# A change to a kernel

A Trainium2 kernel in raw Bass. Each change is traced through the code before it is run; then its result is given, and at the end why.

## The inputs

From the reference program:

~~~python
D_MODEL = 1024
BATCH = 1
SEQ = 512
DEPTH = 2
DEC_BATCH = 8
DEC_SEQ = 8
PAST_LEN = 4096
PAGE_SIZE = 128
N_MIXERS = 2
N_MLSTM = (DEPTH + 1) // 2
N_S5 = DEPTH // 2
M_HEADS = 8
QK_DIM = D_MODEL // 2
V_DIM = D_MODEL
DK = QK_DIM // M_HEADS
DV = V_DIM // M_HEADS
MLSTM_CHUNK = 64
IN_COLS = 2 * QK_DIM + 2 * V_DIM + 2 * M_HEADS
S5_GROUP = 16
S5_GROUPS = D_MODEL // S5_GROUP
S5_STATE = 64
DT_MIN = 0.001
DT_MAX = 0.1
D_FF = 4 * D_MODEL
EPS = 1e-6
kernel_name = "mlstm_s5_hybrid_decode_step"
~~~

The reference program's inputs, by name, type and shape:

~~~text
x_prompt: float32 [1, 512, 1024]
x_sample: float32 [8, 8, 1024]
state_mlstm_C: float32 [1, 8, 8, 64, 128]
state_mlstm_n: float32 [1, 8, 8, 64]
state_mlstm_m: float32 [1, 8, 8]
state_s5_re: float32 [1, 8, 64, 64]
state_s5_im: float32 [1, 8, 64, 64]
norm_mix_g: float32 [2, 1024]
norm_ffn_g: float32 [2, 1024]
norm_final_g: float32 [1024]
mlstm_w_in: float32 [1, 1024, 3088]
mlstm_b_i: float32 [1, 8]
mlstm_b_f: float32 [1, 8]
mlstm_head_norm_g: float32 [1, 1024]
mlstm_w_out: float32 [1, 1024, 1024]
s5_lambda_re: float32 [1, 64, 64]
s5_lambda_im: float32 [1, 64, 64]
s5_log_dt: float32 [1, 64]
s5_b_re: float32 [1, 64, 64, 16]
s5_b_im: float32 [1, 64, 64, 16]
s5_c_re: float32 [1, 64, 16, 64]
s5_c_im: float32 [1, 64, 16, 64]
s5_d: float32 [1, 1024]
s5_w_glu: float32 [1, 1024, 2048]
ffn_w_up: float32 [2, 1024, 4096]
ffn_w_down: float32 [2, 4096, 1024]
~~~

## The kernel

This version passes the check below. Parts that the changes do not touch are left out, as marked.

~~~python
from contextlib import ExitStack
import numpy as np
import concourse.bass as bass
from concourse import mybir
ALU = mybir.AluOpType
ACT = mybir.ActivationFunctionType
F32 = mybir.dt.float32
F32R = mybir.dt.float32r
P = 128
D = 1024
KT = D // P
B = 8
T = 8
TS = B * T
L = 512
N = TS + L
HN = N // 2
COLS = N // T
# ... lines 19 to 24 left out
FF = 4
G = 64
GC = 16
SP = 64
GP = G // 2
# ... lines 30 to 37 left out
I_FFN = (33, 113)
I_GLU = 97
HID0 = (8, 48)
N_SLABS = 177
V_MIX0, V_MIX1, V_FFN0, V_FFN1, V_FIN, V_HEAD, V_SKIP = range(7)
def build(nc, x_prompt, x_sample, st_C, st_n, st_m, st_re, st_im, g_mix, g_ffn, g_fin, w_in, b_i, b_f,
          g_head, w_out, lam_re, lam_im, log_dt, b_re, b_im, c_re, c_im, s5_d, w_glu, w_up, w_down,
          y_prompt, y_sample, p_C, p_n, p_m, p_re, p_im, s_C, s_n, s_m, s_re, s_im):
# ... lines 46 to 51 stand in the diff
    slab_up = [w_up[l].rearrange("(k p) c -> p k c", p=P) for l in range(2)]
    slab_down = [w_down[l].rearrange("(f k p) c -> p f k c", p=P, k=KT) for l in range(2)]
    ctx = ExitStack()
    with ctx:
        def sb(name, shape, dt=F32, stack=None):
            return (stack or ctx).enter_context(nc.sbuf_tensor(name, shape, dt))
# ... lines 58 to 62 left out
        acc = sb("acc", [P, N])
        sqb = sb("sqb", [P, N])
        ident = sb("ident", [P, P])
# ... lines 66 to 69 left out
        cT = sb("cT", [P, 2, GP, GC])
# ... lines 71 to 74 left out
        gs = sb("gs", [8, 32])
# ... lines 76 to 81 left out
        with ExitStack() as late_taps:
            late = sb("late", [P, 2, KT, N], stack=late_taps)
# ... lines 84 to 111 left out
        with ExitStack() as s5_mem:
            EC = sb("EC", [P, GP, SP], stack=s5_mem)
            ES = sb("ES", [P, GP, SP], stack=s5_mem)
            bb = sb("bb", [P, 2, GP, GC], stack=s5_mem)
            PW = sb("PW", [P, 3, T + 1, GP], stack=s5_mem)
            CA = sb("CA", [P, 2, GP, T + 1, GC], stack=s5_mem)
            CT = CA[:].rearrange("p r g j c -> p (r g j c)")
            srow = sb("srow", [P, 4, P], stack=s5_mem)
            prow = sb("prow", [2 * GP, P], stack=s5_mem)
            h0 = sb("h0", [P, 2, B, GP], stack=s5_mem)
            with ExitStack() as ffn_mem:
                rbuf = sb("rbuf", [P, N], stack=ffn_mem)
                tbuf = sb("tbuf", [P, N], stack=ffn_mem)
                qbuf = sb("qbuf", [P, N], stack=ffn_mem)
                braw = sb("braw", [P, 2, GP, GC], stack=ffn_mem)
                braw_row = braw[:, 1].rearrange("p g c -> p (g c)")
                dsel = braw_row[:, 96:112]
                dterm = braw[:, 0, 0:KT, :]
# ... lines 130 to 137 stand in the diff
                hP = sb("hP", [P, 2, GP], stack=s5_run)
                R2 = sb("R2", [P, COLS], stack=s5_run)
            with ExitStack() as glu_mem:
                gbuf = sb("gbuf", [P, N], stack=glu_mem)
                sbuf = sb("sbuf", [P, N], stack=glu_mem)
# ... lines 143 to 151 left out
        with ExitStack() as s5_a:
            U2 = sb("U2", [P, G, COLS], stack=s5_a)
            with ExitStack() as un_mem:
                unat = sb("unat", [P, KT, N], stack=un_mem)
            GT = sb("GT", [P, 2, 8, P], stack=s5_a)
            MT = sb("MT", [P, 2, 8, P], stack=s5_a)
            hN = sb("hN", [P, 2, B, GP], stack=s5_a)
# ... lines 159 to 165 stand in the diff
        with ExitStack() as fin_mem:
            xf = sb("xf", [P, KT, N], stack=fin_mem)
            ybuf = sb("ybuf", [P, NB, D], stack=fin_mem)
        finished = [ys] + [ybuf[:, i] for i in range(NB)]
        ps = ctx.enter_context(nc.psum_tensor("ps", [P, 8, 512], F32))
# ... lines 171 to 178 left out
        def sems(names):
            return [ctx.enter_context(nc.semaphore(n)) for n in names.split()]
        (x_in, vec_in, lam_in, craw_in, nrow_in, gate_in, b_in, st5_in) = sems(
            "x_in vec_in lam_in craw_in nrow_in gate_in b_in st5_in")
        (dve_step, act_step, pool_step) = sems(
            "dve_step act_step pool_step")
        (const_done, xt_done, x_ready, vec_pe, vec_ready, lam_pe, lam_act, lam_dve, craw_pe, craw_ready) = sems(
            "const_done xt_done x_ready vec_pe vec_ready lam_pe lam_act lam_dve craw_pe craw_ready")
        (whi_done, w_ready, slab_done) = sems(
            "whi_done w_ready slab_done")
        (sq_done, sq0_done, sq7_done, acc_done, xhi_done, xg_ready, stat_done, rms_done, R_ready) = sems(
            "sq_done sq0_done sq7_done acc_done xhi_done xg_ready stat_done rms_done R_ready")
        (scaled, squared, hhi_done, hid_ready) = sems(
            "scaled squared hhi_done hid_ready")
        (gate_pe, gate_act, am_ready, q4_clear, q4_ready, m_ready, dec_rhs, tk_pe, ex_ready) = sems(
            "gate_pe gate_act am_ready q4_clear q4_ready m_ready dec_rhs tk_pe ex_ready")
        (att_const, kv_done, kv_act, kv_dve, osig_act, osig_ready, us_done, us_arg, us_exp, es_ready) = sems(
            "att_const kv_done kv_act kv_dve osig_act osig_ready us_done us_arg us_exp es_ready")
        (u_done, s_done, exp_done, p_done, p_masked) = sems(
            "u_done s_done exp_done p_done p_masked")
        (qblk_ready, ncol_ready, pv_done, ot_act, ot_ready, ssq_done, ms_ready, rstd_ready, htok_ready,
         ht_done, hf_ready) = sems(
            "qblk_ready ncol_ready pv_done ot_act ot_ready ssq_done ms_ready rstd_ready htok_ready ht_done "
            "hf_ready")
        (kws_ready, upa_done, upb_done, cb_done, c_new, n_pe, n_rows) = sems(
            "kws_ready upa_done upb_done cb_done c_new n_pe n_rows")
        (bb_done, pool_pre, taps_done, kt_act, taps_set, taps_out, h0_act) = sems(
# ... lines 206 to 220 stand in the diff
            def link(self, ins):
                self.n += 1
                ins.then_inc(self.own, 1)
                self.eng.wait_ge(self.own, self.n)
        def load_slab(sp, base, j, src):
# ... lines 226 to 228 left out
            sp.dma_start(raw[:, s], src).then_inc(raw_in[s], 16)
        def split_hi(act, base, j):
# ... lines 231 to 233 left out
            act.wait_ge(raw_in[s], 16 * (base // 2 + 1) + 16 * j)
            nc.scalar.activation(whi[:, s], raw[:, s], ACT.Copy).then_inc(whi_done, 1)
        def split_lo(dve, base, j):
            s = base % 2
            dve.wait_ge(whi_done, base + 1 + 2 * j)
            nc.vector.tensor_tensor(wlo[:, s], raw[:, s], whi[:, s].bitcast(F32),
                                    ALU.subtract).then_inc(w_ready, 1)
        def product(pe, base, j, rhs, ready=None, ks=range(KT)):
            s = base % 2
            hi, lo = rhs
            if 0 in ks:
                pe.wait_ge(w_ready, base + 1 + 2 * j)
                if base >= 2:
                    pe.wait_ge(ps_free[s], base // 2 + j)
            for k in ks:
                if ready:
                    pe.wait_ge(ready[0], ready[1] + k + 1)
                for n, (w, a) in enumerate(((whi, hi), (whi, lo), (wlo, hi))):
                    for c in range(2):
                        last = nc.tensor.matmul(ps[:, 2 * s + c, 0:HN], w[:, s, k, :],
                                                a[:, k, c * HN:(c + 1) * HN],
                                                start=(k == 0 and n == 0), stop=(k == KT - 1 and n == 2))
            if KT - 1 in ks:
                last.then_inc(slab_done, 1)
# ... lines 258 to 276 left out
        def wait_x(eng, stage, q, j=0):
            if stage == 0:
                eng.wait_ge(x_ready, q + 1)
            else:
                base, step = X_SLABS[stage]
                base += step * q
                eng.wait_ge(ps_free[base % 2], base // 2 + 1 + step * j)
# ... lines 284 to 288 left out
        def prep_lo(dve, k, n, v):
            dve.wait_ge(xhi_done, KT * n + 1 + k)
            nc.vector.scalar_tensor_tensor(tile(xg_lo, k), tile(x, k), gain(v, k), tile(xg_hi, k).bitcast(F32),
                                           ALU.mult, ALU.subtract).then_inc(xg_ready, 1)
        sq0 = (sqb[:], qkvo[:, 23])
        ACC0 = (0, 8, 16, 23, 31, 38)
        def square_sums(pool, stage):
            n0 = ACC0[stage]
            if stage:
                wait_x(pool, stage, 0)
                nc.gpsimd.tensor_tensor(acc[:], x[:, 0], x[:, 0], ALU.mult).then_inc(acc_done, 1)
            for k in range(1, ACC0[stage + 1] - n0):
                pool.wait_ge(acc_done, n0 + k)
                if stage:
                    wait_x(pool, stage, k)
                    nc.gpsimd.tensor_tensor(sqb[:], x[:, k], x[:, k], ALU.mult).then_inc(sq_done, 1)
                    pool.wait_ge(sq_done, n0 - KT - (stage - 1) + k)
                    sq = sqb[:]
                else:
                    pool.wait_ge(sq0_done, k)
                    sq = sq0[k % 2]
                nc.gpsimd.tensor_tensor(acc[:], acc[:], sq, ALU.add).then_inc(acc_done, 1)
# ... lines 311 to 317 stand in the diff
        OFF = [0, 512, 1024, 896]
        block = ctx.enter_context(nc.Block())
        @block.sync
        def _(sp):
# ... lines 322 to 330 left out
            with nc.allow_non_contiguous_dma(reason="80 numbers"):
                sp.dma_start(gs[:, M0:M0 + B], st_m[0].rearrange("b h -> h b")).then_inc(gate_in, 16)
                sp.dma_start(gs[:, BI:BI + 1], b_i.rearrange("a h -> h a")).then_inc(gate_in, 16)
                sp.dma_start(gs[:, BF:BF + 1], b_f.rearrange("a h -> h a")).then_inc(gate_in, 16)
# ... lines 335 to 347 left out
            def load_state(h):
# ... lines 349 to 351 left out
                else:
                    sp.wait_ge(c_out[s], 16 * 3 * (h // 2))
                for b2 in range(2):
                    sp.dma_start(Cst[b2 * DK:(b2 + 1) * DK, s, :, 0:DV],
                                 st_C[0, b2::2, h].rearrange("b d e -> d b e")).then_inc(c_in[s], 16)
# ... lines 357 to 359 left out
            with nc.allow_non_contiguous_dma(reason="72 numbers"):
                sp.dma_start(s_m[0].rearrange("b h -> h b"), gs[:, MPT:MPT + B]).then_inc(out_done, 16)
                sp.dma_start(p_m[0].rearrange("b h -> h b"), gs[:, MPT + B:MPT + B + 1]).then_inc(out_done, 16)
            for h in range(H):
                s = h % 2
                sp.wait_ge(c_new, h + 1)
                for b2 in range(2):
                    sp.dma_start(s_C[0, b2::2, h].rearrange("b d e -> d b e"),
                                 Cst[b2 * DK:(b2 + 1) * DK, s, :, 0:DV]).then_inc(c_out[s], 16)
                sp.dma_start(p_C[0, 0, h], CP[:, s, :]).then_inc(c_out[s], 16)
# ... lines 370 to 378 left out
            def ffn_loads(l):
                up, down = I_FFN[l], I_FFN[l] + 8
# ... lines 381 to 395 left out
                with sp.Fori(0, 4) as j:
                    for q in range(2):
                        load_slab(sp, down + 48 + q, j, slab_down[l][:, FF - 1, :, bass.ds(q * P + j * (2 * P), P)])
            sp.wait_ge(out_done, 16 * 11)
            for s in range(2):
                sp.wait_ge(c_out[s], 16 * 3 * 4)
            for ri, a in enumerate((b_re, b_im)):
                for g2 in range(2):
                    sp.dma_start(braw[g2 * SP:(g2 + 1) * SP, ri],
                                 a[0].rearrange("(a b) p c -> b p a c", b=2)[g2]).then_inc(b_in, 16)
            for hf in range(2):
                for ri, a in enumerate((st_re, st_im)):
                    sp.dma_start(srow[:, 2 * ri + hf, :],
# ... lines 409 to 427 stand in the diff
                    sp.wait_ge(taps_set, 1)
                    sp.dma_start(d_taps.rearrange("(k p) c -> p k c", p=P), ktap[:]).then_inc(taps_out, 16)
            load_u(1)
            def load_taps(k):
                s = k % 2
                if 2 <= k < KT - 2:
                    sp.wait_ge(sy_done, k - 1)
                for i in range(T):
                    sp.dma_start(taps_of[k][i * GC:(i + 1) * GC],
                                 d_taps[k * P:(k + 1) * P, i * GC:i * GC + P].rearrange("(g c) m -> c g m", c=GC)).then_inc(mt_in[s] if k < KT - 2 else late_in[s], 16)
# ... lines 438 to 443 stand in the diff
            def fetch_y(n):
                sp.wait_ge(y2_out[n % 2], 16 * T * (n // 2 + 1))
                for k in groups[n]:
                    if k >= 2:
                        sp.wait_ge(gel_done, k - 1)
                    if k == 1:
                        sp.wait_ge(r2_pe, 1)
                    sp.dma_start(yn[k % 2], d_y[k * P:(k + 1) * P].rearrange("p t b -> p (t b)")).then_inc(yn_in[k % 2], 16)
            for n, group in enumerate(groups):
# ... lines 453 to 458 stand in the diff
                    sp.dma_start(d_y[first * P:(last + 1) * P].rearrange("(g c) t b -> t c g b", c=GC)[i],
                                 U2[i * GC:(i + 1) * GC, 8 * first:8 * last + 8, :]).then_inc(y2_out[n % 2], 16)
                fetch_y(n)
            for i in range(2):
                load_slab(sp, I_GLU + 2 + i, 0, slab_glu[:, :, P + D * (1 - i):2 * P + D * (1 - i)])
            sp.wait_ge(ssend_rows, 1)
            for hf in range(2):
                for ri, a in enumerate((s_re, s_im)):
                    sp.dma_start(a[0].rearrange("b (a g) p -> (b a) (g p)", g=2)[hf * P:(hf + 1) * P],
                                 srow[:, 2 * ri + hf, :]).then_inc(out_done, 16)
            for ri, a in enumerate((p_re, p_im)):
                sp.dma_start(a[0, 0].rearrange("(a g) p -> a (g p)", g=2), prow[ri * GP:(ri + 1) * GP, :]).then_inc(out_done, 16)
# ... lines 471 to 481 left out
            sp.wait_ge(c_out[0], 16 * 3 * 4)
            sp.wait_ge(c_out[1], 16 * 3 * 4)
        @block.gpsimd
        def _(pool):
# ... lines 486 to 517 left out
            for h in range(H):
                nc.gpsimd.tensor_scalar(qkvo[:, 16 + h], qkvo[:, 16 + h], 1.0, 0.5, ALU.add, ALU.mult).then_inc(osig_ready, 1)
# ... lines 520 to 527 left out
            def n_column(h):
                pool.wait_ge(c_in[h % 2], 32 * (h // 2 + 1))
# ... lines 530 to 532 left out
            nc.gpsimd.tensor_tensor(es, es, Msk[:].unsqueeze(1).to_broadcast([TS, H, TS]), ALU.mult).then_inc(es_ready, 1)
# ... lines 534 to 545 left out
            def keys(h):
# ... lines 547 to 554 left out
                nc.gpsimd.tensor_tensor(Kblk[:, s], Kws[0:TS, s, 0, :].unsqueeze(1).to_broadcast([TS, B, DK]),
                                        MB[:].unsqueeze(2).to_broadcast([TS, B, DK]), ALU.mult).then_inc(kws_ready, 1)
# ... lines 557 to 583 left out
            for s in range(2):
                pool.wait_ge(c_out[s], 16 * 3 * 4)
            pool.wait_ge(hid_ready, 8)
# ... lines 587 to 590 left out
            while n < SP:
                step = [t[:, :, n - 1:n].to_broadcast([P, GP, n]) for t in (EC, ES)]
                tmp = [CT[:, i * GP * 32:i * GP * 32 + GP * n].rearrange("p (g c) -> p g c", c=n) for i in range(2)]
# ... lines 594 to 599 left out
            for m in (1, 2, 4):
                step = [PW[:, i, m:m + 1, :].to_broadcast([P, m, GP]) for i in range(2)]
                tmp = [ptmp[:, i, 0:m * GP].rearrange("p (m g) -> p m g", m=m) for i in range(2)]
# ... lines 603 to 606 left out
            tmp = [ptmp[:, i, 0:GP * GC].rearrange("p (g c) -> p g c", g=GP) for i in range(2)]
# ... lines 608 to 610 left out
            own.link(nc.gpsimd.tensor_tensor(dsel, braw_row[:, 64:80], braw_row[:, 80:96], ALU.add))
            own.link(nc.gpsimd.tensor_tensor(dterm, dsel.unsqueeze(1).to_broadcast([P, KT, GC]),
                                             vec[:, V_SKIP, :].unsqueeze(2).to_broadcast([P, KT, GC]), ALU.mult))
            for k in range(KT):
                g = slice(4 * k, 4 * k + 4)
                c = [cT[:, ri, g, :].unsqueeze(2).to_broadcast([P, 4, T + 1, GC]) for ri in range(2)]
                a = [PW[:, v, :, g].rearrange("p j g -> p g j").unsqueeze(3).to_broadcast([P, 4, T + 1, GC]) for v in range(3)]
                tmp = [ptmp[:, i].rearrange("p (g j c) -> p g j c", g=4, c=GC) for i in range(2)]
                t = nc.gpsimd.tensor_tensor
                t(tmp[0], c[0], a[0], ALU.mult)
                own.link(t(tmp[1], c[1], a[1], ALU.mult))
                own.link(t(CA[:, 0, g], tmp[0], tmp[1], ALU.subtract))
# ... lines 623 to 628 stand in the diff
            for g2 in range(2):
                hf = slice(g2 * SP, (g2 + 1) * SP)
# ... lines 631 to 672 stand in the diff
                last = nc.gpsimd.tensor_tensor(hN[:, ri], hN[:, ri], tmp[2 + ri], ALU.add)
                if not ri:
                    own.link(last)
            last.then_inc(pool_pre, 1)
            pool.wait_ge(pool_pre, 1)
# ... lines 678 to 680 left out
        def _(act):
# ... lines 682 to 699 left out
            for k in range(KT):
                prep_hi(act, k, 0, 0, 0, V_MIX0)
                if k == 0:
                    nc.scalar.activation(acc[:], x[:, 0], ACT.Square).then_inc(acc_done, 1)
# ... lines 704 to 720 left out
            nc.scalar.activation(gs[:, DEC:DEC + B], gs[:, DEC:DEC + B], ACT.Exp).then_inc(gate_act, 1)
# ... lines 722 to 732 left out
            nc.scalar.activation(dcy[DK:P], ps[DK:P, 6, 0:64].rearrange("p (h b c) -> p h b c", h=H, c=2)[:, :, :, 1],
                                 ACT.Copy).then_inc(ex_ready, 1)
            act.wait_ge(ps_free[0], 12)
            act.wait_ge(ps_free[1], 11)
# ... lines 737 to 739 left out
            act.wait_ge(ps_free[1], 12)
            act.wait_ge(ps_free[0], 13)
            nc.scalar.activation(qkvo[:, 22:24, :], qkvo[:, 22:24, :], ACT.Tanh, scale=0.5).then_inc(osig_act, 1)
            for i in range(0, 12, 2):
                act.wait_ge(kv_done, i + 1)
                r = 2 * (i % 4)
                if i < 4:
                    nc.scalar.activation(Ktok[:, 1:5, i, :], ps[:, r, :].rearrange("p (i c) -> p i c", i=NB), ACT.Copy)
                    nc.scalar.activation(Ktok[0:TS, 0, i, :], ps[0:TS, r + 1, 0:P], ACT.Copy).then_inc(kv_act, 1)
                else:
                    nc.scalar.activation(Vtok[:, 1:5, i - 4, 0:DV], ps[:, r, :].rearrange("p (i c) -> p i c", i=NB), ACT.Copy)
                    nc.scalar.activation(Vtok[0:TS, 0, i - 4, 0:DV], ps[0:TS, r + 1, 0:P], ACT.Copy).then_inc(kv_act, 1)
# ... lines 752 to 760 left out
            def head_hi(h):
                act.wait_ge(hf_ready, h + 1)
                nc.scalar.activation(hid_hi[:, h], qkvo[:, 16 + h], ACT.Copy).then_inc(hhi_done, 1)
# ... lines 764 to 766 left out
            for h in range(H + 1):
# ... lines 768 to 776 left out
                if h < H:
# ... lines 778 to 782 left out
                    nc.scalar.activation(Is[:], ps[0:TS, 5, 2 * E1:3 * E1], ACT.Copy, scale=EX[0:TS, 0, 64 + h:65 + h]).then_inc(ot_act, 1)
# ... lines 784 to 787 left out
            nc.scalar.activation(TK[0:H, 1, 0:DK], ps[0:H, 7, 0:DK], ACT.Copy).then_inc(n_rows, 1)
            with act.Fori(0, 4) as j:
# ... lines 790 to 792 left out
            def up_act(base, j, e, n, first=False):
                s = base % 2
                act.wait_ge(slab_done, base + 1 + 2 * j)
                nc.scalar.activation(halves(rbuf[:]), slab_ps(s), ACT.Relu).then_inc(ps_free[s], 1)
                split_hi(act, base + 2, j)
                if first:
                    rms(act, 1 + n)
                act.wait_ge(scaled, 32 * n + 1 + e)
# ... lines 801 to 815 stand in the diff
                    up_act(base, j, e, l, first)
                    nc.scalar.activation(tile(hid_hi, k), qbuf[:], ACT.Copy).then_inc(hhi_done, 1)
                for e in range(2):
                    tile_up(up + e, 0, e, e, e == 0)
# ... lines 820 to 832 stand in the diff
                    act.wait_ge(taps_done, 1)
                    nc.scalar.activation(h0[:].rearrange("p r b g -> p (r b g)"), ps[:, 4, :], ACT.Copy).then_inc(h0_act, 1)
                    for r in range(2):
# ... lines 836 to 843 stand in the diff
                    for q in range(2):
                        split_hi(act, down + 50 + q, j)
            act.wait_ge(out_done, 16 * 11)
            for s in range(2):
                act.wait_ge(c_out[s], 16 * 3 * 4)
            ffn_act(0)
            def gelu(k):
                act.wait_ge(yn_in[k % 2], 16 * (k // 2 + 1))
                act.wait_ge(hid_ready, HID0[1] - KT + k)
                nc.scalar.activation(blocks(yv[:]), steps(yn[k % 2]), ACT.Gelu_apprx_tanh).then_inc(gel_done, 1)
                act.wait_ge(gel_done, k + 1)
                if k >= KT - 2:
                    act.wait_ge(sy_done, KT)
                nc.scalar.activation(hid_hi[:, k], yv[:], ACT.Copy).then_inc(hhi_done, 1)
# ... lines 858 to 865 stand in the diff
                    nc.scalar.activation(U2[:, 8 * k:8 * k + 8, :].rearrange("p (q a) b -> p a q b", a=2),
                                         ps[:, 6:8, 0:4 * COLS].rearrange("p a (q b) -> p a q b", q=4),
                                         ACT.Copy).then_inc(yev_ready, 1)
                for k in GELUS.get(i, ()):
                    gelu(k)
            act.wait_ge(ssend_pe, 1)
            nc.scalar.activation(srow[:].rearrange("p a b -> p (a b)"), ps[:, 4, :], ACT.Copy)
            nc.scalar.activation(prow[:], ps[0:2 * GP, 5, 0:P], ACT.Copy).then_inc(ssend_rows, 1)
            with act.Fori(0, 4) as j:
                for q in range(2):
# ... lines 876 to 878 left out
                    act.wait_ge(ps_free[0], I_GLU // 2 + 1 + q + 2 * j)
                    nc.scalar.activation(halves(gbuf[:]), slab_ps(1), ACT.Tanh, scale=0.5).then_inc(ps_free[1], 1)
# ... lines 881 to 890 left out
            for i in range(5):
                n = TS if i == 0 else P
                act.wait_ge(yt_done, i + 1)
                nc.scalar.activation(finished[i][:, 0:512], ps[0:n, YB[i], :], ACT.Copy, scale=fin[0:n, i:i + 1]).then_inc(y_act, 1)
        @block.vector
        def _(dve):
# ... lines 897 to 928 left out
            def scale_in(base, j, t):
                s = base % 2
                dve.wait_ge(slab_done, base + 1 + 2 * j)
                V.tensor_tensor(halves(tile(qkvo, t)), slab_ps(s), halves(R[:]), ALU.mult).then_inc(ps_free[s], 1)
# ... lines 933 to 974 left out
            V.tensor_tensor(gs[:, DEC:DEC + B], u[:, T - 1:TS:T], gs[:, M0:M0 + B], ALU.add).then_inc(m_ready, 1)
            V.tensor_copy(Q4[96:104, 0:TS], gw[:, GT1, 0:TS]).then_inc(q4_ready, 1)
            def c_columns(ri):
                dve.wait_ge(craw_pe, ri + 1)
                for g2 in range(2):
                    hf = slice(g2 * SP, (g2 + 1) * SP)
# ... lines 981 to 1020 left out
            V.tensor_tensor(gw[:, LF, 0:64].rearrange("k (h b) -> k h b", h=H),
                            ident[0:8, 0:8].unsqueeze(2).to_broadcast([8, H, B]),
                            gs[:, DEC:DEC + B].unsqueeze(1).to_broadcast([8, H, B]), ALU.mult).then_inc(dec_rhs, 1)
# ... lines 1024 to 1056 left out
            def states_b(h):
                dve.wait_ge(upb_done, h + 1)
                if h >= 2:
                    dve.wait_ge(c_out[h % 2], 16 * 3 * (h // 2))
# ... lines 1061 to 1070 left out
            def gated_lo(h):
                dve.wait_ge(hhi_done, h + 1)
                V.tensor_tensor(hid_lo[:, h], qkvo[:, 16 + h], hid_hi[:, h].bitcast(F32), ALU.subtract).then_inc(hid_ready, 1)
            dve.wait_ge(us_done, 1)
            V.tensor_tensor(Es.rearrange("s (h t) -> s h t", h=H), ps[0:TS, 7, :].rearrange("s (h t) -> s h t", h=H),
                            TK[0:TS, 0, 0:H].unsqueeze(2).to_broadcast([TS, H, TS]), ALU.add).then_inc(us_arg, 1)
# ... lines 1077 to 1080 left out
            def head_norm(h):
# ... lines 1082 to 1087 left out
                V.tensor_scalar(st5[:, 4, :], st5[:, 3, :], 1.0 / DV, EPS, ALU.mult, ALU.add).then_inc(ms_ready, 1)
# ... lines 1089 to 1093 left out
            for h in range(H + 1):
# ... lines 1095 to 1104 left out
                if h < H:
                    dve.wait_ge(ot_act, h + 1)
                    V.tensor_tensor(OT[0:TS, 0, :], ps[0:TS, 5, E1:2 * E1], Is[:], ALU.add).then_inc(ot_ready, 1)
# ... lines 1108 to 1110 left out
            def add_down(base, j, m):
                s = base % 2
                dve.wait_ge(slab_done, base + 1 + 2 * j)
                V.tensor_tensor(halves(tile(x, m)), halves(tile(x, m)), slab_ps(s), ALU.add).then_inc(ps_free[s], 1)
# ... lines 1115 to 1119 left out
            def ffn_dve(l):
                up, down = I_FFN[l], I_FFN[l] + 8
                def tile_up(base, j, e, k, first=False):
                    s = base % 2
                    if first:
                        split_lo(dve, base + 2, j)
                        inv_rms(dve, 1 + l)
                    dve.wait_ge(ps_free[s], base // 2 + 1 + j)
                    V.tensor_tensor(tbuf[:], rbuf[:], R[:], ALU.mult).then_inc(scaled, 1)
                    if not first:
                        split_lo(dve, base + 2, j)
                    dve.wait_ge(hhi_done, HID0[l] + 1 + e)
                    V.tensor_tensor(tile(hid_lo, k), qbuf[:], tile(hid_hi, k).bitcast(F32),
                                    ALU.subtract).then_inc(hid_ready, 1)
# ... lines 1134 to 1167 left out
            def normalised(k):
                dve.wait_ge(u2_in[k // 4], 16 * T)
                u = U2[:, 8 * k:8 * k + 8, :]
                V.tensor_tensor(u, u, R2[:].unsqueeze(1).to_broadcast([P, 8, COLS]), ALU.mult).then_inc(un_ready, 1)
            normalised(0)
            normalised(1)
            def states(k):
# ... lines 1175 to 1179 left out
                dve.wait_ge(v_done, k + 1)
# ... lines 1181 to 1184 left out
                if k == 0:
                    dve.wait_ge(u_out, 16 * KT)
                own.link(V.tensor_copy(hN[:, :, :, g].rearrange("p r b g -> p r g b"), v0))
                V.tensor_tensor(rot[:, 0], rot[:, 0], rot[:, 1], ALU.add)
                V.tensor_tensor(rot[:, 2], rot[:, 2], rot[:, 3], ALU.subtract).then_inc(h_ready, 1)
                dve.wait_ge(h_ready, k + 1)
# ... lines 1191 to 1197 left out
                if k >= 2:
                    dve.wait_ge(sy_done, k - 1)
# ... lines 1200 to 1202 left out
                V.tensor_copy(hP[:, :, g], Hst[:, s, :, :, COLS]).then_inc(hst_ready, 1)
            def gelu_lo(k):
                dve.wait_ge(hhi_done, HID0[1] - KT + 1 + k)
                V.tensor_tensor(hid_lo[:, k], yv[:], hid_hi[:, k].bitcast(F32), ALU.subtract).then_inc(hid_ready, 1)
            dve.wait_ge(s5_set, 1)
# ... lines 1208 to 1214 left out
            with dve.Fori(0, 4) as j:
                for q in range(2):
                    base = I_GLU + 2 * q
                    split_lo(dve, base + 2, 2 * j)
                    dve.wait_ge(ps_free[1], base // 2 + 1 + 2 * j)
                    V.tensor_scalar(sbuf[:], gbuf[:], 1.0, 0.5, ALU.add, ALU.mult).then_inc(sig_done, 1)
# ... lines 1221 to 1226 left out
                    V.tensor_tensor(tile(x, k), tile(x, k), tb2[:], ALU.add).then_inc(ps_free[0], 1)
# ... lines 1228 to 1239 left out
        def _(pe):
            pe.wait_ge(const_done, 1)
            pe.wait_ge(vec_in, 16 * 5)
            nc.tensor.transpose(ps[:, 4, 0:56], vrow[:], ident[0:56, 0:56]).then_inc(vec_pe, 1)
            pe.wait_ge(nrow_in, 16 * 8)
            nc.tensor.transpose(ps[:, 7, 0:32], nrow[:], ident[0:32, 0:32]).then_inc(vec_pe, 1)
            pe.wait_ge(x_in, 16 * 5)
            for k in range(KT):
# ... lines 1248 to 1252 left out
                nc.tensor.transpose(ps[:, r + 1, 0:TS], xtok[0:TS, 0, k * P:(k + 1) * P],
                                    ident[0:TS, 0:TS]).then_inc(xt_done, 1)
            pe.wait_ge(x_ready, KT - 1)
            pe.wait_ge(const_done, 2)
            xg, hid = (xg_hi, xg_lo), (hid_hi, hid_lo)
# ... lines 1258 to 1301 left out
            pe.wait_ge(ps_free[0], 13)
            pe.wait_ge(ps_free[1], 12)
            pe.wait_ge(ex_ready, 2)
            for i in range(12):
# ... lines 1306 to 1313 left out
                nc.tensor.transpose(ps[0:TS, r + 1, 0:P], qkvo[:, 4 + i, 0:TS], ident[:]).then_inc(kv_done, 1)
# ... lines 1315 to 1331 left out
            def heads_out(h):
# ... lines 1333 to 1338 left out
                nc.tensor.transpose(ps[:, 7, 448:512], Htok[0:TS, 0, :], ident[0:TS, 0:TS]).then_inc(ht_done, 1)
# ... lines 1340 to 1403 left out
            nc.tensor.transpose(ps[0:H, 7, 0:DK], nP[:], ident[0:DK, 0:DK]).then_inc(n_pe, 1)
            for i in range(2):
                product(pe, I_OUT + i, 0, hid, (hid_ready, 0), (KT - 1,))
            with pe.Fori(0, 3) as j:
                for q in range(2):
                    product(pe, 27 + q, j, hid)
            def taps():
                pe.wait_ge(bb_done, 1)
                for k in range(KT):
                    for q in range(4):
                        g = 4 * k + q
                        for ri in range(2):
                            last = nc.tensor.matmul(ps[32 * q:32 * q + 32, 6 + k // 4, k % 4 * P:(k % 4 + 1) * P],
                                                    bblk[:, ri, g].rearrange("p a c -> p (a c)"),
                                                    CA[:, ri, g, 0:T, :].rearrange("p j c -> p (j c)"),
                                                    start=(ri == 0), stop=(ri == 1))
                pe.wait_ge(st5_in, 64)
# ... lines 1421 to 1435 stand in the diff
                product(pe, up, 0, xg, (xg_ready, KT * (1 + l)))
                stats(pe, 1 + 2 * l)
                product(pe, up + 1, 0, xg)
# ... lines 1439 to 1464 stand in the diff
                for q in range(4):
# ... lines 1466 to 1472 stand in the diff
                s = k % 2
                pe.wait_ge(hst_ready, k + 1)
                if k < KT - 2:
                    pe.wait_ge(mt_in[s], 16 * T * (k // 2 + 1))
                else:
                    pe.wait_ge(late_in[s], 16 * T)
                if k:
                    pe.wait_ge(yev_ready, k)
                for q in range(4):
                    o = [ps[:, 6 + g2, q * COLS:(q + 1) * COLS] for g2 in range(2)]
                    for g2 in range(2):
                        nc.tensor.matmul(o[g2], taps_of[k][:, 2 * q + g2, :], U2[:, 8 * k + 2 * q + g2, :], start=True, stop=False)
                    for ri in range(2):
                        for g2 in range(2):
                            st = slice(g2 * SP, (g2 + 1) * SP)
                            last = nc.tensor.matmul(o[g2], CA[st, ri, 4 * k + q, 1:T + 1, :].rearrange("p j c -> p (j c)"),
                                                    Hst[st, s, ri, q, 0:COLS], start=False, stop=(ri == 1))
                last.then_inc(sy_done, 1)
            pe.wait_ge(ps_free[0], I_GLU // 2 + 1)
            pe.wait_ge(ps_free[1], I_GLU // 2)
# ... lines 1493 to 1511 stand in the diff
                    answers(i - 1)
            pe.wait_ge(pool_pre, 1)
            for i in range(4):
                nc.tensor.transpose(ps[:, 4, i * P:(i + 1) * P], hN[:, i // 2].rearrange("p b g -> p (b g)")[:, i % 2 * P:(i % 2 + 1) * P], ident[:])
            nc.tensor.transpose(ps[0:2 * GP, 5, 0:P], hP[:].rearrange("p r g -> p (r g)"), ident[:]).then_inc(ssend_pe, 1)
            for ks in (range(KT - 1), (KT - 1,)):
                for i in range(2):
                    product(pe, I_GLU + i, 0, hid, (hid_ready, HID0[1] - KT), ks)
            with pe.Fori(0, 7) as j:
                for q in range(2):
                    product(pe, I_GLU + 2 + q, j, hid)
# ... lines 1523 to 1526 left out
            for c in range(0, N, 64):
                hf, i = (0, 0) if c == 0 else ((c - TS) // 64 % 2, 1 + (c - TS) // P)
# ... lines 1529 to 1533 left out
            pe.wait_ge(ps_free[0], N_SLABS // 2 + 1)
            pe.wait_ge(ps_free[1], N_SLABS // 2)
# ... lines 1536 to 1564 left out
~~~

## The check

Each version is built for the chip and then run in the instruction-level simulator with its race detector on. The run must end, and the outputs must be finite and agree with the reference within bounds. A version can fail by a data race, a semaphore race, a deadlock, NaN or inf, wrong values, a read of memory that it has not written, or a refusal by the build. The simulator fills memory that was never written with NaN and refuses most reads of bytes that still belong to an earlier tile.

## Change 1, to the kernel above

~~~diff
--- before.py
+++ after.py
@@ -46,6 +46,7 @@
     d_taps = nc.dram_tensor("d_taps", (D, TAPS), F32, kind="Internal").ap()
     d_u = nc.dram_tensor("d_u", (D, T, COLS), F32, kind="Internal").ap()
     d_y = nc.dram_tensor("d_y", (D, T, COLS), F32, kind="Internal").ap()
+    d_gain = nc.dram_tensor("d_gain", (KT, 2, P, 4 * P), F32, kind="Internal").ap()
     slab_in = w_in[0].rearrange("(k p) c -> p k c", p=P)
     slab_out = w_out[0].rearrange("(k p) c -> p k c", p=P)
     slab_glu = w_glu[0].rearrange("(k p) c -> p k c", p=P)
@@ -130,8 +131,6 @@
                 ptmp = sb("ptmp", [P, 2, N], stack=ffn_mem)
             rowsel = ptmp[:, 0, 0:11 * GC]
             with ExitStack() as s5_run:
-                GS = sb("GS", [P, 2, 4, T * GC], stack=s5_run)
-                gtmp = sb("gtmp", [P, 4, T * GC], stack=s5_run)
                 rot = sb("rot", [P, 4, 4, SP], stack=s5_run)
                 rho = sb("rho", [P, 4, SP], stack=s5_run)
                 Hst = sb("Hst", [P, 2, 2, 4, COLS + 1], stack=s5_run)
@@ -159,7 +158,14 @@
         yn, yv = (sqb[:], R[:]), acc
         taps_of = [MT[:, k % 2] for k in range(KT - 2)] + [
             late[:, i, KT - 2:KT].rearrange("p a n -> p (a n)")[:, 0:8 * P].rearrange("p (g m) -> p g m", g=8) for i in range(2)]
-        gains_by = (GS[:], cT[:].rearrange("p r (q j) c -> p r q (j c)", q=4))
+        gains_by = (ptmp[:].rearrange("p r n -> p (r n)")[:, 0:2 * 4 * P].rearrange("p (r q c) -> p r q c", r=2, q=4),
+                    cT[:].rearrange("p r (q j) c -> p r q (j c)", q=4))
+        gtmp = braw_row.rearrange("p (q c) -> p q c", q=4)
+        staged = (acc[:, 0:4 * P], sqb[:, 0:4 * P])
+        GT_LATE = {2: (0, 2), 3: (1, 2), 4: (0, 4), 5: (1, 4)}
+        gains_of = [GT[:, k % 2] if k not in GT_LATE else
+                    late[:, GT_LATE[k][0], GT_LATE[k][1]:GT_LATE[k][1] + 2].rearrange("p a n -> p (a n)")[:, 0:8 * P]
+                    .rearrange("p (g m) -> p g m", g=8) for k in range(KT)]
         with ExitStack() as taps_mem:
             bblk = sb("bblk", [P, 2, GP, 2, GC], stack=taps_mem)
             ktap = sb("ktap", [P, KT, TAPS], stack=taps_mem)
@@ -206,15 +212,15 @@
             "bb_done pool_pre taps_done kt_act taps_set taps_out h0_act")
         (u_ready, u_out, row_sel, r2_pe, r2_act, r2_ready, un_ready) = sems(
             "u_ready u_out row_sel r2_pe r2_act r2_ready un_ready")
-        (s5_set, gs_ready, gt_done, gt_ready, v_done, h_ready, hst_ready, sy_done, yev_ready, gel_done) = sems(
-            "s5_set gs_ready gt_done gt_ready v_done h_ready hst_ready sy_done yev_ready gel_done")
+        (s5_set, gs_ready, gt_done, gt_staged, gt_out, v_done, h_ready, hst_ready, sy_done, yev_ready, gel_done) = sems(
+            "s5_set gs_ready gt_done gt_staged gt_out v_done h_ready hst_ready sy_done yev_ready gel_done")
         (ssend_pe, ssend_rows, sig_done, glu_done) = sems(
             "ssend_pe ssend_rows sig_done glu_done")
         (fin_pe, fin_act, fin_ready, xf_ready, yt_done, y_act, y_dve, y_out, out_done) = sems(
             "fin_pe fin_act fin_ready xf_ready yt_done y_act y_dve y_out out_done")
-        raw_in, ps_free, c_in, c_out, u2_in, mt_in, late_in, yn_in, y2_out = (
+        raw_in, ps_free, c_in, c_out, u2_in, mt_in, late_in, yn_in, y2_out, gt_in, gt_late = (
             [ctx.enter_context(nc.semaphore(f"{n}{s}")) for s in range(2)]
-            for n in ("raw_in", "ps_free", "c_in", "c_out", "u2_in", "mt_in", "late_in", "yn_in", "y2_out"))
+            for n in ("raw_in", "ps_free", "c_in", "c_out", "u2_in", "mt_in", "late_in", "yn_in", "y2_out", "gt_in", "gt_late"))
         class Steps:
             def __init__(self, eng, own):
                 self.eng, self.own, self.n = eng, own, 0
@@ -311,7 +317,6 @@
         def last_squares(dve, stage):
             wait_x(dve, stage, KT - 1)
             nc.vector.tensor_tensor(R[:], x[:, KT - 1], x[:, KT - 1], ALU.mult).then_inc(sq7_done, 1)
-        GB = (6, 2, 0, 2, 0, 2, 0, 2)
         GELUS = {4: (0,), 5: (1,), 6: (2,), 7: (3, 4), 8: (5,), 9: (6,), 10: (7,)}
         GELU_LOS = {4: (0,), 5: (1,), 7: (2, 3, 4), 8: (5,), 9: (6,), 10: (7,)}
         YB = (0, 2, 6, 0, 2)
@@ -409,19 +414,33 @@
                                  a[0].rearrange("b (a g) p -> (b a) (g p)", g=2)[hf * P:(hf + 1) * P]).then_inc(st5_in, 16)
             ffn_loads(0)
             def load_u(half):
-                sp.wait_ge(u_out, 16 * 4 * (half + 1))
+                sp.wait_ge(u_out, 16 * (KT if half else 5))
                 g = slice(half * G // 2, (half + 1) * G // 2)
                 for i in range(T):
                     sp.dma_start(U2[i * GC:(i + 1) * GC, g, :],
                                  d_u.rearrange("(g c) t b -> t c g b", c=GC)[T - 1 - i, :, g]).then_inc(u2_in[half], 16)
+            def load_gains(k):
+                if k in GT_LATE:
+                    landed = gt_late[k % 2]
+                else:
+                    landed = gt_in[k % 2]
+                    if k < 2:
+                        sp.wait_ge(u_out, 16 * 5)
+                        sp.wait_ge(gt_out, 16 * 2 * KT)
+                    else:
+                        sp.wait_ge(v_done, k - 5)
+                sp.dma_start(gains_of[k].rearrange("p (r q) c -> p r (q c)", r=2),
+                             d_gain[k].rearrange("r p c -> p r c")).then_inc(landed, 16)
             for k in range(KT):
                 if k < 6:
                     load_slab(sp, I_FFN[0] + 58 + k, 0, slab_down[0][:, FF - 1, :, (k + 2) * P:(k + 3) * P])
                 else:
                     load_slab(sp, I_GLU + k - 6, 0, slab_glu[:, :, D * (7 - k):D * (7 - k) + P])
-                if k == 4:
+                if k == 5:
                     sp.wait_ge(taps_out, 16)
                     load_u(0)
+                    load_gains(0)
+                    load_gains(1)
                 sp.wait_ge(u_ready, k + 1)
                 sp.dma_start(d_u[k * P:(k + 1) * P].rearrange("p t b -> p (t b)"), unat[:, k]).then_inc(u_out, 16)
                 if k == 3:
@@ -438,6 +457,8 @@
             load_taps(0)
             load_taps(1)
             sp.wait_ge(slab_done, I_GLU)
+            for k in GT_LATE:
+                load_gains(k)
             load_taps(KT - 2)
             load_taps(KT - 1)
             groups = ((0, 1), (2, 3), (4,), (5,), (6,), (7,))
@@ -453,6 +474,9 @@
                 for k in group:
                     if k + 2 < KT - 2:
                         load_taps(k + 2)
+                if n == 0:
+                    load_gains(6)
+                    load_gains(7)
                 first, last = group[0], group[-1]
                 sp.wait_ge(yev_ready, last + 1)
                 for i in range(T):
@@ -623,6 +647,27 @@
                 t(tmp[0], c[0], a[2], ALU.mult)
                 own.link(t(tmp[1], c[1], a[0], ALU.mult))
                 own.link(t(CA[:, 1, g], tmp[0], tmp[1], ALU.subtract))
+            def gains(k):
+                g = slice(4 * k, 4 * k + 4)
+                v = [bb[:, ri, g, :].unsqueeze(2).to_broadcast([P, 4, T, GC]) for ri in range(2)]
+                a = [PW[:, ri, 0:T, g].rearrange("p j g -> p g j").unsqueeze(3).to_broadcast([P, 4, T, GC]) for ri in range(2)]
+                gs = gains_by[k % 2]
+                re, im, tmp = (t.rearrange("p g (j c) -> p g j c", c=GC) for t in (gs[:, 0], gs[:, 1], gtmp))
+                t = nc.gpsimd.tensor_tensor
+                if k:
+                    pool.wait_ge(gs_ready, k)
+                    pool.wait_ge(gt_staged, 2 * k)
+                    pool.wait_ge(gt_out, 16 * 2 * k)
+                if k >= 2:
+                    pool.wait_ge(gt_done, k - 1)
+                t(re, v[0], a[0], ALU.mult)
+                own.link(t(tmp, v[1], a[1], ALU.mult))
+                own.link(t(re, re, tmp, ALU.subtract))
+                t(im, v[0], a[1], ALU.mult)
+                own.link(t(tmp, v[1], a[0], ALU.mult))
+                t(im, im, tmp, ALU.add).then_inc(gs_ready, 1)
+            for k in range(KT):
+                gains(k)
             pool.wait_ge(slab_done, I_FFN[0] + 56)
             own.link(nc.gpsimd.memset(bblk[:], 0.0))
             own.link(nc.gpsimd.memset(ktap[:, :, 0:PAD], 0.0))
@@ -631,42 +676,20 @@
                 last = nc.gpsimd.tensor_copy(bblk[hf, :, :, g2, :], bb[hf])
             last.then_inc(bb_done, 1)
             pool.wait_ge(bb_done, 1)
-            def gains(k):
-                g = slice(4 * k, 4 * k + 4)
-                v = [bb[:, ri, g, :].unsqueeze(2).to_broadcast([P, 4, T, GC]) for ri in range(2)]
-                a = [PW[:, ri, 0:T, g].rearrange("p j g -> p g j").unsqueeze(3).to_broadcast([P, 4, T, GC]) for ri in range(2)]
-                gs = gains_by[k % 2]
-                re, im, tmp = (t.rearrange("p g (j c) -> p g j c", c=GC) for t in (gs[:, 0], gs[:, 1], gtmp[:]))
-                t = nc.gpsimd.tensor_tensor
-                if k:
-                    pool.wait_ge(gs_ready, k)
-                if k >= 2:
-                    pool.wait_ge(gt_done, k - 1)
-                t(re, v[0], a[0], ALU.mult)
-                own.link(t(tmp, v[1], a[1], ALU.mult))
-                own.link(t(re, re, tmp, ALU.subtract))
-                t(im, v[0], a[1], ALU.mult)
-                own.link(t(tmp, v[1], a[0], ALU.mult))
-                t(im, im, tmp, ALU.add).then_inc(gs_ready, 1)
-            pool.wait_ge(hid_ready, HID0[0] + 32)
-            gains(0)
             pool.wait_ge(kt_act, 2)
             own_tap = ktap[:, :, PAD:PAD + GC]
             nc.gpsimd.tensor_tensor(own_tap, own_tap, dterm, ALU.add).then_inc(taps_set, 1)
-            gains(1)
+            pool.wait_ge(gt_done, KT)
             own.link(nc.gpsimd.memset(rowsel, 0.0))
             nc.gpsimd.memset(rowsel[:, 7 * GC:8 * GC], 1.0).then_inc(row_sel, 1)
+            pool.wait_ge(gt_out, 16 * 2 * KT)
             square_sums(pool, 2)
             pool.wait_ge(r2_pe, 1)
             own.link(nc.gpsimd.memset(Hst[:, :, :, :, B:B + 1], 0.0))
             nc.gpsimd.memset(rho[:], 0.0).then_inc(s5_set, 1)
-            for k in range(2, KT):
-                gains(k)
             pool.wait_ge(h_ready, KT)
-            pool.wait_ge(gt_done, KT)
-            pool.wait_ge(gs_ready, KT)
             a8 = [PW[:, ri, T:T + 1, :].to_broadcast([P, B, GP]) for ri in range(2)]
-            tmp = [GS[:, i // 2, 2 * (i % 2):2 * (i % 2) + 2, :].rearrange("p a b -> p (a b)").rearrange("p (b g) -> p b g", b=B)
+            tmp = [cT[:].rearrange("p r g c -> p (r g c)")[:, i * B * GP:(i + 1) * B * GP].rearrange("p (b g) -> p b g", b=B)
                    for i in range(4)]
             cmul(tmp[2], tmp[3], a8, (h0[:, 0], h0[:, 1]), tmp)
             for ri in range(2):
@@ -801,15 +824,13 @@
                 nc.scalar.activation(qbuf[:], tbuf[:], ACT.Square).then_inc(squared, 1)
                 act.wait_ge(squared, 32 * n + 1 + e)
                 return nc.scalar.activation
-            def gains_out(k):
-                s = k % 2
-                act.wait_ge(gt_done, k + 1)
-                if k >= 2:
-                    act.wait_ge(v_done, k - 1)
-                elif k == 0:
-                    act.wait_ge(u_out, 16 * 4)
-                nc.scalar.activation(GT[:, s].rearrange("p (r q) c -> p r (q c)", r=2), ps[:, GB[k]:GB[k] + 2, :],
-                                     ACT.Copy).then_inc(gt_ready, 1)
+            def gains_out(k, i):
+                act.wait_ge(gt_done, k + 1 + 2 * i)
+                for ri in range(2):
+                    nc.scalar.activation(staged[ri], ps[:, 6 + ri, :], ACT.Copy).then_inc(gt_staged, 1)
+                act.wait_ge(gt_staged, 2 * k + 2 + 4 * i)
+                for ri in range(2):
+                    act.dma_start(d_gain[bass.ds(k + 2 * i, 1), ri].rearrange("k p c -> p (k c)"), staged[ri]).then_inc(gt_out, 16)
             def ffn_act(l):
                 up, down = I_FFN[l], I_FFN[l] + 8
                 def tile_up(base, j, e, k, first=False):
@@ -820,13 +841,24 @@
                 with act.Fori(1, 4) as j:
                     for q in range(2):
                         tile_up(up + q, j, q + 2 * j, q + 2 * j)
-                with act.Fori(0, FF - 1) as f:
+                def middle(f):
                     with act.Fori(0, 4) as j:
                         for q in range(2):
                             split_hi(act, down + 2 + q, 8 * f + j)
-                    with act.Fori(0, 4) as j:
-                        for q in range(2):
-                            tile_up(up + 16 + q, 8 * f + j, 8 + q + 8 * f + 2 * j, q + 2 * j)
+                if l == 0:
+                    for f in range(FF - 1):
+                        middle(f)
+                        with act.Fori(0, 2) as i:
+                            for q in range(4):
+                                tile_up(up + 16 + 16 * f + q, 2 * i, 8 + 8 * f + q + 4 * i, q + 4 * i)
+                                if f and q % 2:
+                                    gains_out(4 * (f - 1) + q // 2, i)
+                else:
+                    with act.Fori(0, FF - 1) as f:
+                        middle(f)
+                        with act.Fori(0, 4) as j:
+                            for q in range(2):
+                                tile_up(up + 16 + q, 8 * f + j, 8 + q + 8 * f + 2 * j, q + 2 * j)
                 if l == 0:
                     for q in range(3):
                         split_hi(act, down + 50 + q, 0)
@@ -836,8 +868,6 @@
                         nc.scalar.activation(ktap[:, 4 * r:4 * r + 4, PAD:TAPS], ps[:, 6 + r, :].rearrange("p (k c) -> p k c", k=4),
                                              ACT.Copy).then_inc(kt_act, 1)
                     for q in range(3, KT):
-                        if q == 6:
-                            gains_out(0)
                         split_hi(act, down + 50 + q, 0)
                     return
                 with act.Fori(0, 3) as j:
@@ -858,8 +888,6 @@
             act.wait_ge(r2_pe, 1)
             nc.scalar.activation(R2[:], ps[:, 6, 0:COLS], ACT.Sqrt, bias=eps[:, 0:1], scale=1.0 / D).then_inc(r2_act, 1)
             for i in range(KT + 3):
-                if i + 1 < KT:
-                    gains_out(i + 1)
                 if 0 <= i - 1 < KT:
                     k = i - 1
                     act.wait_ge(sy_done, k + 1)
@@ -1421,15 +1449,11 @@
                 for i in range(4):
                     last = nc.tensor.transpose(ps[:, 4, i * P:(i + 1) * P], srow[:, i, :], ident[:])
                 last.then_inc(taps_done, 1)
-            def gains_turn(k):
-                pe.wait_ge(gs_ready, k + 1)
-                if k == 0:
-                    pe.wait_ge(kt_act, 2)
-                elif k >= 3:
-                    pe.wait_ge(gt_ready, k - 1)
+            def gains_turn(k, i):
+                pe.wait_ge(gs_ready, k + 1 + 2 * i)
                 for ri in range(2):
                     for q in range(4):
-                        last = nc.tensor.transpose(ps[:, GB[k] + ri, q * P:(q + 1) * P], gains_by[k % 2][:, ri, q, :], ident[:])
+                        last = nc.tensor.transpose(ps[:, 6 + ri, q * P:(q + 1) * P], gains_by[k % 2][:, ri, q, :], ident[:])
                 last.then_inc(gt_done, 1)
             def ffn_pe(l):
                 up, down = I_FFN[l], I_FFN[l] + 8
@@ -1439,26 +1463,37 @@
                 with pe.Fori(0, 3) as j:
                     for q in range(2):
                         product(pe, up + 2 + q, j, xg)
-                with pe.Fori(0, FF - 1) as f:
+                def middle(f):
                     product(pe, down, 8 * f, hid, (hid_ready, HID0[l] + 8 * f))
                     product(pe, down + 1, 8 * f, hid)
                     with pe.Fori(0, 3) as j:
                         for q in range(2):
                             product(pe, down + 2 + q, 8 * f + j, hid)
-                    with pe.Fori(0, 4) as j:
-                        for q in range(2):
-                            product(pe, up + 16 + q, 8 * f + j, xg)
+                if l == 0:
+                    for f in range(FF - 1):
+                        middle(f)
+                        with pe.Fori(0, 2) as i:
+                            for q in range(4):
+                                product(pe, up + 16 + 16 * f + q, 2 * i, xg)
+                                if f and q % 2:
+                                    gains_turn(4 * (f - 1) + q // 2, i)
+                else:
+                    with pe.Fori(0, FF - 1) as f:
+                        middle(f)
+                        with pe.Fori(0, 4) as j:
+                            for q in range(2):
+                                product(pe, up + 16 + q, 8 * f + j, xg)
                 product(pe, down + 48, 0, hid, (hid_ready, HID0[l] + 24))
                 for i in range(1, KT):
                     if l == 0 and i == 3:
                         taps()
-                    if l == 0 and i == 4:
-                        gains_turn(0)
                     product(pe, down + 48 + i, 0, hid)
             ffn_pe(0)
             def block_sums(k):
-                s = k % 2
-                pe.wait_ge(gt_ready, k + 1)
+                if k in GT_LATE:
+                    pe.wait_ge(gt_late[k % 2], 16 * (k // 2))
+                else:
+                    pe.wait_ge(gt_in[k % 2], 16 * (1 + (k > 1)))
                 if k:
                     pe.wait_ge(h_ready, k)
                 pe.wait_ge(un_ready, k + 1)
@@ -1466,7 +1501,7 @@
                     for g2 in range(2):
                         hf = slice(g2 * SP, (g2 + 1) * SP)
                         for ri in range(2):
-                            last = nc.tensor.matmul(ps[hf, 4 + ri, q * COLS:(q + 1) * COLS], GT[:, s, 4 * ri + q, hf],
+                            last = nc.tensor.matmul(ps[hf, 4 + ri, q * COLS:(q + 1) * COLS], gains_of[k][:, 4 * ri + q, hf],
                                                     U2[:, 8 * k + 2 * q + g2, :], start=True, stop=True)
                 last.then_inc(v_done, 1)
             def answers(k):
@@ -1493,19 +1528,15 @@
             pe.wait_ge(acc_done, ACC0[3])
             pe.wait_ge(sq7_done, 1)
             pe.wait_ge(row_sel, 1)
-            pe.wait_ge(gt_ready, 1)
             for i in range(T):
                 hf, c = slice(i // 4 * 64, i // 4 * 64 + 64), (7 - i % 4) * GC
                 for a in (acc, R):
                     last = nc.tensor.matmul(ps[hf, 6, 0:COLS], rowsel[:, c:c + 64], a[:, T - 1 - i::T],
                                             start=(i % 4 == 0 and a is acc), stop=(i % 4 == 3 and a is R))
             last.then_inc(r2_pe, 1)
-            gains_turn(1)
             pe.wait_ge(h0_act, 1)
             pe.wait_ge(r2_act, 1)
             for i in range(KT + 1):
-                if 0 < i < KT - 1:
-                    gains_turn(i + 1)
                 if i < KT:
                     block_sums(i)
                 if i:
~~~

### Trace

1. The diff, in order.
   - `d_gain` (8, 2, 128, 512) is a new DRAM buffer.
   - `GS` and `gtmp` lose their SBUF. `gains_by[0]` moves to `ptmp`, `gtmp` to `braw_row`, and staging uses `acc` and `sqb`.
   - `GT_LATE` and `gains_of` place gains 2 to 5 in `late`, the rest in `GT`.
   - `gt_ready` goes. `gt_staged`, `gt_out`, `gt_in[2]` and `gt_late[2]` are added. `GB` goes.
   - SP: `load_u(0)` moves to k == 5 with a wait of 80, and `load_gains` is added at three places.
   - Pool: `gains` moves ahead of `bblk`, and the last temporaries move to `cT`.
   - ACT: `gains_out` becomes copies of banks 6 and 7 plus DMAs inside FFN 0, whose middle loop is unrolled.
   - PE: `gains_turn` moves into the same loop, and `block_sums` waits on the load semaphores.

2. Does the rewritten loop visit the same slabs? Old index: up+16+q+16f+2j. New: base up+16+16f+q with j = 2i, so up+16+16f+q+4i. For f=0, i=0 it gives 49..52, and i=1 gives 53..56. For f=2, i=1, q=3 it gives 33+16+32+3+4 = 88. The tile argument q+4i runs 0..7 and e runs 8+8f..15+8f, as before. `gains_turn` is called for f=1 with 0, 1, 2, 3 and for f=2 with 4..7, parity q//2 throughout. The sequence agrees.

3. Can Pool, PE and ACT block each other? PE turn k waits for `gs_ready` k+1. Pool `gains(k)` waits for `gt_staged` 2k, `gt_out` 32k and, from k=2, `gt_done` k-1. ACT stages k-1 after its own tile and `gt_done` k. For k=1: staged 2, out 32, both supplied by gain 0. For k=7: 14 and 224, supplied by gain 6. No link points forward, so the chain advances.

4. Are banks 6 and 7 and the staging tiles protected between gains? PE writing gain k has seen `gs_ready` k+1, behind which lie `gt_staged` 2k (both copies of k-1 read) and `gt_out` 32k (both DMAs landed). ACT rewrites `acc` and `sqb` only after `gt_done` k+1, behind the same waits. Only 2k DMAs have been issued when Pool waits for 32k, so that count has one meaning.

5. Can `taps()` overwrite banks 6 and 7 while gain 7 is still being copied? It is called before product down+51, after product down+50. That product needs the split of slab down+50, and `split_hi(act, down + 50 + q, 0)` follows `gains_out` of gain 7 on ACT, which is a strict FIFO by the Trainium skill's TensorE page. `up_act` itself splits only to base+2 = 90 = down+49. The split's `whi_done`, then `w_ready`, puts both copies before the tap matmuls.

6. Borrowed SBUF. `ptmp` has 1152 elements and 1024 are used; the last CA subtract is linked before `gains(0)`. `braw_row` has 32*16 = 512 = 4*128, and `dsel` was consumed through linked operations. `rowsel` is cleared after `gt_done` 8. `acc` is rewritten by `square_sums(pool, 2)` after `gt_out` 256. The final temporaries need 4*8*32 = 1024 elements, exactly `cT`, after `gt_done` 8. Each reuse has its wait.

7. `GT` lies over `unat` from its start: 8192 bytes, against 2304 per tile, so tiles 0..3. At k == 5 five stores have been issued and `load_gains(0)` waits for `u_out` 80, all five. `load_u(0)` changes from 64 to 80 with the move. Both waits name the full issued count.

8. `GT` is refilled by gains 6 and 7 on waits `v_done` 1 and 2, when `block_sums(0)` and `block_sums(1)` have read it. PE then waits for `gt_in` 32 at k=6 and 7. At the earlier waits of 16, the second load on that semaphore cannot be issued, since it needs the `v_done` that follows them. These two semaphores are unambiguous.

9. Do GELU outputs overwrite the gains in `late`? The visible `late_in` and `sy_done` waits suggest `late` shares the hidden tiles; the aliasing lines are left out. Even then, `gelu(2)` runs at i=6 after `sy_done` 6, which PE gives after `block_sums(6)`, so gains 2..5 have been read. The loads start after `slab_done` I_GLU, when the FFN 0 products are over. That reuse has an order.

10. Do the `gt_late` counts keep the same separation? The loop `for k in GT_LATE: load_gains(k)` takes the branch `landed = gt_late[k % 2]`, which contains no wait. It issues gain 2 to `gt_late[0]`, 3 to `gt_late[1]`, 4 to `gt_late[0]`, 5 to `gt_late[1]`, back to back. `block_sums(2)` waits for 16*(2//2) = 16 on `gt_late[0]`; `block_sums(4)` waits for 32. For gain 3 it is 16 on `gt_late[1]`, with gain 5 outstanding on the same semaphore.

11. Could one SP queue make the 16 mean gain 2? The Trainium skill's DMA page says each participating engine adds its own +1, that completion is not FIFO per issuing engine, and that two DMAs in flight on one semaphore can meet the first one's threshold before it has landed. Ten engines of gain 2 plus six of gain 4 make 16 here. PE would then read part of `late[:, 0, 2:4]` before its write.

12. Does another wait on PE's path close it? `block_sums(2)` also waits for `h_ready` 2 and `un_ready` 3, neither of which depends on the gain loads. SP's `late_in` waits belong to gains' neighbours, the taps, and PE meets them only from answers(6). Nothing holds gain 4 until gain 2 is consumed, unlike `load_taps`, which waits for `sy_done`. The ambiguity remains on both late semaphores.

13. New operands: PE transposes go to PSUM, ACT reads PSUM and writes SBUF, and the DMAs join SBUF and DRAM only. In the store, `k p c -> p (k c)` groups a dimension of size 1; the Trainium skill does not say how a builder views that, and no printed line makes it fail.

14. Ranking: the waits for gains 2 and 3 can be met by increments of gains 4 and 5, and this holds by construction, since all four loads are issued unconditionally. The possible early read of `late` is its consequence. The expected result is a semaphore race report, first at `gt_late`.

Verdict before the run: it fails with a semaphore race (chance of passing: 8 in 100).

### Result

The version failed with a semaphore race.

~~~text
SemaphoreRace: PE (I-7900) waits for semaphore $237 gt_late0 >= 16, which can be met by SP (I-387) (incremented it to 16) and also by SP (I-389) (incremented it to 32): on hardware the wait may pass after either.
~~~

## Trying a fix

Steps 10 to 12 found this. PE (I-7900) is the wait for 16 in `block_sums(2)`; SP (I-387) loads gain 2 and SP (I-389) gain 4, both on `gt_late0`. Gains 3 and 5 repeat it on `gt_late[1]`. Waiting for 32 counts every load already issued.

~~~diff
--- before.py
+++ after.py
@@ -1492,5 +1492,5 @@
             def block_sums(k):
                 if k in GT_LATE:
-                    pe.wait_ge(gt_late[k % 2], 16 * (k // 2))
+                    pe.wait_ge(gt_late[k % 2], 16 * 2)
                 else:
                     pe.wait_ge(gt_in[k % 2], 16 * (1 + (k > 1)))
~~~

Each late semaphore receives exactly two loads, so 32 has one meaning and the loads of all four gains precede their reads. SP issues them without waiting for any block sum, so no cycle appears and no semaphore or space is added. The remaining risk is a second fault further on, in the reuse of `late` or of the moved `s5_run` tiles; the printed waits order those, which makes a pass likely. Chance of passing: 82 in 100.

The patched version passed the check.

The run confirms that a wait for both loads closes the race on both late semaphores; the patched version was not run on a chip. The patch cures the fault but adds order: gain 4 can no longer load beside `block_sums(2)`, nor gain 5 beside `block_sums(3)`. "every load already issued" is false: PE may start waiting before SP issues them. "the printed waits order those" guesses at left-out aliasing of `late`. `gt_in` needs no mending.

## Why change 1 failed

The deciding rule is the one that step 11 names: a DMA's engines add their own increments as they finish, so two DMAs in flight on one semaphore can fill the first threshold together. Before the change no gain came by DMA: ACT copied each one and raised `gt_ready`, which `block_sums(k)` awaited at k + 1. On a chip PE could read part of `late[:, 0, 2:4]` before gain 2's data is there (not run).

The trace in hindsight. The verdict before the run was right, by the right cause: step 10 decided it, and step 11 supplied the rule.

Step 12 is false in two phrases. "neither of which depends on the gain loads": `h_ready` 2 follows `v_done` 2, and `block_sums(0)` and `block_sums(1)` first wait for `gt_in`. So it depends on gains 0 and 1, but on none of gains 2 to 5, and the conclusion stands. "SP's `late_in` waits": the printed waits on `late_in` are PE's, and SP's taps loads increment it.

Step 9 rested on left-out aliasing lines, and step 13 left the builder's view of the store open. The patched version keeps those lines and passed, so the doubt in step 13 is settled for the build and the simulator.

To carry over. When a change issues several DMA loads back to back, check for each shared completion semaphore that the next load on it is held until the wait for the previous one has passed or until the previous load's full increment has arrived, or that the wait counts all of them; a growing threshold on one issuing queue does not separate them.
